# A change to a kernel

A Trainium2 kernel in raw Bass. Each change is traced through the code before it is run; then its result is given, and at the end why.

## The inputs

From the reference program:

~~~python
D_MODEL = 1024
BATCH = 1
SEQ = 512
DEPTH = 1
HEAD_DIM = 64
ROPE_THETA = 10000.0
EPS = 1e-6
ATTN_SCALE = HEAD_DIM ** -0.5
Q_BLOCK = 128
DSA_HEADS = 8
DSA_Q_RANK = 256
DSA_KV_RANK = 128
IDX_HEADS = 8
IDX_DIM = 64
IDX_SCALE = IDX_HEADS ** -0.5 * IDX_DIM ** -0.5
DSA_TOPK_MAX = 256
NSA_HEADS = 8
NSA_KV_HEADS = 2
NSA_GROUP = NSA_HEADS // NSA_KV_HEADS
CMP_BLOCK = 32
CMP_STRIDE = 16
SLC_BLOCK = 64
SLC_COUNT = 16
WINDOW = 512
FORCE_BONUS = 1e4
MIX_WIDTH = DSA_HEADS * HEAD_DIM + NSA_HEADS * HEAD_DIM
IN_SIZES = (DSA_Q_RANK, DSA_KV_RANK, IDX_DIM, IDX_HEADS,
            NSA_HEADS * HEAD_DIM, 3 * 2 * NSA_KV_HEADS * HEAD_DIM, NSA_HEADS * 3)
IN_WIDTH = sum(IN_SIZES)
MEM_LEN = 256
XATTN_HEADS = 4
XATTN_HEAD_DIM = 128
D_FF = 4 * D_MODEL
GRID_W = 64
CTX_LEN = 256
N_ADA = 6
HG_HEADS = 8
HG_DK = 128
HG_DV = 128
HG_CHUNK = 64
CONV_CH = 1024
CONV_K = 31
ATT_HEADS = 8
ATT_KV_HEADS = 4
ATT_GROUP = ATT_HEADS // ATT_KV_HEADS
HEAD_DIM_2 = 128
PEER_HEADS = 8
def setup_inputs(seed=0):
    out = dict(first_inputs(seed))
    for name, value in second_inputs(seed + 1).items():
        if name != "x":
            out[name + "_2"] = value
    return out
def setup_inputs(seed=0):
    import zlib
    import numpy as np
    out = dict(_drawn_inputs(seed))
    spreads = {}
    factors = {'dsa_ckv_g': 4.19,
     'dsa_qn_g': 6.202,
     'dsa_kn_g': 6.979,
     'nsa_qn_g': 6.222,
     'nsa_kn_g': 5.336,
     'norm2_g': 7.792,
     'mem_norm_g': 5.128,
     'xq_norm_g': 7.234,
     'xk_norm_g': 7.205,
     'norm3_g': 4.834,
     'conv_b_2': 60.778,
     'conv_ln_g_2': 19.187,
     'conv_ln_b_2': 19.49,
     'att_qn_g_2': 11.268}
    for name, (base, spread) in spreads.items():
        noise = np.random.default_rng([zlib.crc32(name.encode()), seed]).standard_normal(out[name].shape)
        drawn = base * np.exp(spread * noise) if base else spread * noise
        out[name] = __import__('jax').numpy.asarray(drawn.astype(out[name].dtype))
    for name, factor in factors.items():
        out[name] = (out[name] * factor).astype(out[name].dtype)
    return out
~~~

## The kernel

This version passes the check below. Parts that the changes do not touch are left out, as marked.

~~~python
from contextlib import ExitStack
import itertools
import numpy as np
import concourse.bass as bass
from concourse import mybir
F32 = mybir.dt.float32
U32 = mybir.dt.uint32
U8 = mybir.dt.uint8
ALU = mybir.AluOpType
ACT = mybir.ActivationFunctionType
AX = mybir.AxisListType.X
EPS = 1e-6
# ... lines 13 to 33 left out
    def step(self, *name):
        self.n += 1
        if name:
            self.named[name] = self.n
        return self.sem, 1
    def at(self, *name):
        return self.sem, self.named.get(name, 1) if not self.known else self.named[name]
# ... lines 41 to 54 left out
    P = property(lambda self: self.line("tensor"))
    A = property(lambda self: self.line("scalar"))
    V = property(lambda self: self.line("vector"))
# ... lines 58 to 65 left out
def drain(g, n):
    for _ in range(n):
        if next(g, 0) == 0:
            return
def build(nc, d, out):
    ctx = ExitStack()
    with ctx:
# ... lines 73 to 75 left out
        A = ctx.enter_context(nc.sbuf_tensor("arena", [128, NF], F32))
        LM = ctx.enter_context(nc.sbuf_tensor("lmask", [128, 15 * 128], U8))
        PS = ctx.enter_context(nc.psum_tensor("ps", [128, 8, 512], F32))
# ... lines 79 to 82 left out
        BANKS = tuple(range(8))
        user, turn, where = {}, {}, {}
        def bank(t, which, line, *name):
            k = turn.get(which, 0)
            turn[which] = k + 1
            b = which[k % len(which)]
            if b in user:
                t.wait_ge(*user[b][0].at(*user[b][1]))
            user[b] = (line, name)
            where[line, name] = b
            return b
        def held(line, *name):
            return where.get((line, name), 0)
        NSLOT = 3
        CTXP = (2, 4, 6, 3, 5, 7, 16, 17)
        ORDER = ([("w_in", c) for c in range(4)] + [("w_ada", c) for c in range(9)] + [("w_cmp", 0), ("w_cmp", 1)]
# ... lines 99 to 106 stand in the diff
        used = {}
        def panel(name, c=0):
            k = ORDER.index((name, c))
            n = 8 * 224 if (name, c) == ("w_in", 3) else 4096
            return A[:, (k % NSLOT) * 4096:(k % NSLOT) * 4096 + n]
        def w3(name, c=0, k=8):
            return panel(name, c).rearrange("p (k n) -> p k n", k=k)
        def loaded(name, c=0):
            k = ORDER.index((name, c))
            n = sum(ORDER[j][0] != "scratch" for j in range(k % NSLOT, k + 1, NSLOT))
            return slot_sem[k % NSLOT], 16 * n
        def done(name, c, line):
            used[name, c] = (line.sem, line.n)
        def before_slot(name, c=0):
            k = ORDER.index((name, c))
            return used.get(ORDER[k - NSLOT], (slot_sem[0], 1))
# ... lines 123 to 129 left out
        X = take(4096).rearrange("p (i n) -> p i n", i=4)
        HTf = take(4096)
        HT = HTf.rearrange("p (k n) -> p k n", k=8)
# ... lines 133 to 167 left out
        def trans_scalar(a, st, tag, dst, nt, nk=8, flip=0, g=None):
# ... lines 169 to 174 left out
        def trans_vector(v, st, tag, dst, nt, nk=8, flip=0, g=None):
# ... lines 176 to 183 left out
        def mm_tok(t, b, hT, nk, w, n, i):
            for k in range(nk):
                x = t.matmul(PS[:, b, 0:n], hT[:, k, i * 128:(i + 1) * 128], w[:, k, :], start=k == 0, stop=k == nk - 1)
            return x
# ... lines 188 to 213 left out
        def weights(s, first, last):
            for name, c in ORDER[first:last]:
# ... lines 216 to 220 left out
                s.dma_start(panel(name, c), d[name.rstrip("+")][c] if src is None else src
                            ).then_inc(slot_sem[ORDER.index((name, c)) % NSLOT], 16)
# ... lines 223 to 248 left out
        def proj_tensor(t):
            t.wait_ge(*n1.A.at("h", 7))
            t.wait_ge(*n1.V.at("h", 6))
            for c in range(4):
                n = proj_width(c)
                t.wait_ge(*loaded("w_in", c))
                for i in range(4):
                    f = 4 * c + i
                    b = bank(t, BANKS, pj.A if f % 2 else pj.V, "f", f)
                    mm_tok(t, b, HT, 8, w3("w_in", c), n, i).then_inc(*pj.P.step("f", f))
# ... lines 259 to 310 left out
            v.tensor_scalar(SS[:, 8:12], SS[:, 0:4], 1.0 / 256, EPS, ALU.mult, ALU.add).then_inc(*lp.V.step("va"))
# ... lines 312 to 685 left out
        s_cx, s_gl = sem("s_cx"), sem("s_gl")
# ... lines 687 to 834 left out
                        st.V.own(v).tensor_tensor(r[:, 3:4], u["part"], r[:, 3:4], ALU.mult).then_inc(*st.V.step())
# ... lines 836 to 1095 left out
        def xattn_tensor(t):
# ... lines 1097 to 1103 left out
            t.wait_ge(*loaded("w_xq"))
            for i in range(4):
                b = bank(t, BANKS, xa.A, "q", i)
                mm_tok(t, b, HT, 8, w3("w_xq"), 512, i).then_inc(*xa.P.step("q", i))
# ... lines 1108 to 1117 left out
        def xattn_scalar(a):
# ... lines 1119 to 1122 left out
            for i in range(4):
                a.wait_ge(*xa.P.at("q", i))
                a.activation(QX[:, i, :], PS[:, held(xa.A, "q", i), :], ACT.Copy).then_inc(*xa.A.step("q", i))
# ... lines 1126 to 1130 left out
        def xattn_gpsimd(g):
            for i in range(4):
                drain(head_norm_gpsimd(g, xa, i, 4, ST2), 10)
        def xattn_vector(v):
            for i in range(4):
                v.wait_ge(*xa.A.at("q", i))
                drain(head_norm_vector(v, xa, i, QX[:, i, :], 4, 128, pr("xqn"), SQf[:, 0:512], ST2), 10)
# ... lines 1138 to 1146 left out
        s_spill = sem("s_spill")
        def ffn_gpsimd(g):
# ... lines 1149 to 1152 left out
            g.dma_start(XS, X.rearrange("p i n -> p (i n)")).then_inc(s_spill, 16)
# ... lines 1154 to 1168 left out
        def ffn_tensor(t):
            wait_all(t, xo.V)
            for c in range(8):
                t.wait_ge(*loaded("w_ff_in", c))
                for a in range(4):
                    b = bank(t, BANKS, ff.A, "h", 4 * c + a)
                    mm_feat(t, b, HT, 8, w3("w_ff_in", c), a, 512).then_inc(*ff.P.step("h", 4 * c + a))
                done("w_ff_in", c, ff.P)
            t.wait_ge(*ff.V.at("h", 31))
            for c in range(2):
                for kk in range(4):
# ... lines 1180 to 1182 left out
                            modulated_tensor(t, X, 4, "mx", k)
                    t.wait_ge(*loaded("w_ff_out", 4 * c + kk))
# ... lines 1185 to 1195 left out
                modulated_tensor(t, X, 4, "mx", k)
# ... lines 1197 to 1204 left out
        def ffn_vector(v):
# ... lines 1206 to 1214 left out
            for k in range(4):
                modulated_vector(v, 4, HT, 0, "mx", k)
            add_x(1)
            for k in range(4, 8):
                modulated_vector(v, 4, HT, 0, "mx", k)
        top[0] = BASE
# ... lines 1221 to 1227 stand in the diff
        STG = A[:, NF - 1024:NF]
        asd = stage("aside")
        def aside_tensor(t):
            for j, f in enumerate(ASIDE):
                t.wait_ge(*loaded("w_in2", f))
                w = w3("w_in2", f)
                for i in range(4):
# ... lines 1235 to 1241 stand in the diff
                    x.then_inc(*asd.P.step(j, i))
                    done("w_in2", f, asd.P)
                    yield
        def aside_scalar(a):
            for j in range(NA):
                for i in range(4):
                    yield
                    if i % 2 == 0 and (i or j):
                        a.wait_ge(s_gd[j if i else j - 1], 16 if i else 32)
                    a.wait_ge(*asd.P.at(j, i))
                    a.activation(STG[:, 512 * (i % 2):512 * (i % 2) + 512], PS[:, held(asd.A, j, i), :], ACT.Copy
                                 ).then_inc(*asd.A.step(j, i))
                    yield
        def aside_gpsimd(g):
            for j in range(NA):
                for i in range(4):
                    yield
                    if i % 2:
                        g.wait_ge(*asd.A.at(j, i))
                        g.dma_start(GD[j, :, 512 * (i - 1):512 * (i + 1)], STG).then_inc(s_gd[j], 16)
                    yield
        Q, KF, KBk, BF, BB = [take(2048) for _ in range(5)]
        V = take(2048).rearrange("p (i n) -> p i n", i=4)
        TFo = top[0]
# ... lines 1266 to 1279 left out
        STf = A[:, TFo + 3072:TFo + 7168]
# ... lines 1281 to 1288 left out
        def c3(ap):
            return ap.rearrange("p (c t) -> p c t", t=128)
# ... lines 1291 to 1310 stand in the diff
                v.tensor_tensor(u[:, 15:527], u[:, 15:527], cv, ALU.mult).then_inc(*tap.V.step())
                tap.V.own(v).tensor_scalar(cv, u[:, 0:512], dw[:, k:k + 1], pr("cb")[:, k:k + 1], ALU.mult, ALU.add
                                           ).then_inc(*tap.V.step())
                yield
                for j in range(1, 31):
                    tap.V.own(v).scalar_tensor_tensor(out=cv, in0=u[:, j:j + 512], scalar=dw[:, 8 * j + k:8 * j + k + 1], in1=cv,
# ... lines 1317 to 1340 stand in the diff
            a.activation(lf, B, ACT.Abs).then_inc(*st.A.step())
            yield
# ... lines 1343 to 1370 left out
        class Beside:
            def __init__(self, *work):
                self.work = list(work)
            def steps(self, n):
                while n and self.work:
                    if next(self.work[0], 0) == 0:
                        self.work.pop(0)
                    else:
                        n -= 1
        LEVELS = [(dr, w) for dr in range(2) for w in (64, 32, 16, 8, 4, 2, 1)]
        ALLSTEPS = 10 ** 6
        def sides(ap, w):
            return ap.rearrange("p (n s t) -> p n s t", s=2, t=w)
        def hgrn_tensor(t, gq, fill):
# ... lines 1385 to 1389 left out
            t.wait_ge(*loaded("w_in2", gq))
            for f in range(4):
                b = bank(t, BANKS, st.V, "q", f)
                mm_feat(t, b, HT, 8, w3("w_in2", gq), f, 512).then_inc(*st.P.step("q", f))
            done("w_in2", gq, st.P)
            for dr in range(2):
                c = 2 + 2 * dr + gq
                t.wait_ge(*loaded("w_in2", c))
                for f in range(4):
                    b = bank(t, BANKS, st.A, "z", dr, f)
                    mm_feat(t, b, HT, 8, w3("w_in2", c), f, 512).then_inc(*st.P.step("z", dr, f))
                done("w_in2", c, st.P)
            c = 6 + gq
            t.wait_ge(*loaded("w_in2", c))
            for i in range(4):
# ... lines 1405 to 1412 stand in the diff
                nc_ = (2, 4)[part]
                n = 128 * nc_
                for dr in range(2):
                    t.wait_ge(*st.V.at("kd", part, dr))
                    for h in range(4):
                        fill(1 if gq == 0 else 0)
# ... lines 1419 to 1429 left out
            for hp in range(2):
                def blend(lv):
                    dr, w = LEVELS[lv]
                    W = sides(WL[lv % 4], w)[:, :, 1 - dr, :]
                    t.wait_ge(*st.V.at("wk", hp, lv))
                    for h in range(2):
# ... lines 1436 to 1440 left out
                        x.then_inc(*st.P.step("bl", hp, lv, h))
# ... lines 1442 to 1446 left out
                t.wait_ge(*st.V.at("dsum", hp))
                q2 = Q[:, 1024 * hp:1024 * hp + 1024]
                for h in range(2):
# ... lines 1450 to 1453 left out
                    x.then_inc(*st.P.step("dg", hp, h))
                t.wait_ge(*st.V.at("dg", hp, 1))
                t.wait_ge(*st.V.at("qf", hp))
                for h in range(2):
# ... lines 1458 to 1465 left out
                    x.then_inc(*st.P.step("o", hp, h))
                if hp == 0:
                    t.wait_ge(*st.A.at("o", 0, 1))
            c = 8 + gq
            t.wait_ge(*loaded("w_in2", c))
            for i in range(4):
                b = bank(t, BANKS, st.V, "g", i)
                mm_tok(t, b, HT, 8, w3("w_in2", c), 512, i).then_inc(*st.P.step("g", i))
            done("w_in2", c, st.P)
            t.wait_ge(*st.V.at("og", 3))
            trans_tensor(t, st, "ot", O3, 4, nk=4)
        def hgrn_scalar(a, gq, fill):
            st = hg[gq]
            if gq:
# ... lines 1480 to 1490 stand in the diff
                for f in range(4):
                    ps = PS[:, held(st.A, "z", dr, f), :]
# ... lines 1493 to 1514 stand in the diff
                    a.activation(el[dr], el[dr], ACT.Exp).then_inc(*st.A.step())
                    a.activation(kd[dr], kd[dr], ACT.Exp).then_inc(*st.A.step("kd", part, dr))
            for part in range(2):
                n = (256, 512)[part]
                for dr in range(2):
                    for h in range(4):
                        fill(1 if gq == 0 else 0)
                        a.wait_ge(*st.P.at("kt", part, dr, h))
                        a.activation(KDT[h % 2][:, 0:n], PS[:, held(st.A, "kt", part, dr, h), 0:n], ACT.Copy
                                     ).then_inc(*st.A.step("kt", part, dr, h))
            for hp in range(2):
                for lv in range(14):
# ... lines 1527 to 1532 stand in the diff
                for h in range(2):
                    hh = 2 * hp + h
                    a.wait_ge(*st.P.at("o", hp, h))
                    a.activation(O3[:, :, 128 * hh:128 * hh + 128], tiles(PS[:, held(st.A, "o", hp, h), :]), ACT.Copy
                                 ).then_inc(*st.A.step("o", hp, h))
            for i in range(4):
                a.wait_ge(*st.P.at("g", i))
                a.activation(KF[:, 512 * i:512 * i + 512], PS[:, held(st.V, "g", i), :], ACT.Sigmoid).then_inc(*st.A.step("g", i))
            if gq == 0:
                a.wait_ge(s_spill, 16)
            trans_scalar(a, st, "ot", OX2[:, 4 * gq:4 * gq + 4, :], 4, nk=4)
        def hgrn_gpsimd(g, gq, fill):
            st = hg[gq]
            if gq:
# ... lines 1547 to 1558 stand in the diff
            st = hg[gq]
            if gq:
# ... lines 1561 to 1579 stand in the diff
                beside.steps(ALLSTEPS)
            def decay(part, dr, B, kd, el):
                edge = 127 if dr == 0 else 0
# ... lines 1583 to 1587 left out
            def states(part, dr, el):
                nc_ = (2, 4)[part]
                order = list(range(nc_)) if dr == 0 else list(range(nc_))[::-1]
# ... lines 1591 to 1617 left out
            for hp in range(2):
                sl = slice(1024 * hp, 1024 * hp + 1024)
                q2, kd2, b2 = Q[:, sl], (KF[:, sl], KBk[:, sl]), (BF[:, sl], BB[:, sl])
# ... lines 1621 to 1626 stand in the diff
                    v.wait_ge(*st.A.at("we", hp, lv))
                    v.tensor_tensor(Wb[:, :, dr, :], Wb[:, :, dr, :], Kb[:, :, dr, :], ALU.mult).then_inc(*st.V.step())
                    v.tensor_tensor(Wb[:, :, 1 - dr, :], Wb[:, :, 1 - dr, :], Qb[:, :, 1 - dr, :], ALU.mult).then_inc(*st.V.step("wk", hp, lv))
                def settle(lv):
                    dr, w = LEVELS[lv]
                    m = sides(LM[:, 128 * lv:128 * lv + 128], w)[:, :, 1 - dr, :].unsqueeze(1).broadcast_to([128, 4, 64 // w, w])
                    for h in range(2):
                        o4 = P3[:, h, :, :].rearrange("p c (n s t) -> p c n s t", s=2, t=w)[:, :, :, 1 - dr, :]
                        d4 = PS[:, held(st.V, "set", hp, lv, h), 0:256].rearrange("p (c n t) -> p c n t", c=4, t=w)
                        v.wait_ge(*st.P.at("bl", hp, lv, h))
                        st.V.own(v).copy_predicated(o4, m, d4).then_inc(*st.V.step("set", hp, lv, h))
                for lv, (dr, w) in enumerate(LEVELS):
                    Wb, Bb = sides(WL[lv % 4], w), sides(b2[dr], w)
                    nb = 1024 // (2 * w)
                    ref = (Bb[:, :, 0, w - 1:w] if dr == 0 else Bb[:, :, 1, 0:1]).broadcast_to([128, nb, w])
                    if lv > 3:
                        v.wait_ge(*st.P.at("bl", hp, lv - 4, 1))
                    v.tensor_tensor(Wb[:, :, dr, :], ref, Bb[:, :, dr, :], ALU.subtract).then_inc(*st.V.step())
                    v.tensor_tensor(Wb[:, :, 1 - dr, :], Bb[:, :, 1 - dr, :], ref, ALU.subtract).then_inc(*st.V.step("wd", hp, lv))
                    if lv:
# ... lines 1647 to 1652 stand in the diff
                v.tensor_tensor(WL[0], kd2[0], kd2[1], ALU.add).then_inc(*st.V.step("dsum", hp))
                settle(13)
                m = LM[:, 128 * 14:128 * 15].unsqueeze(1).broadcast_to([128, 4, 128])
                for h in range(2):
                    v.wait_ge(*st.P.at("dg", hp, h))
                    st.V.own(v).copy_predicated(P3[:, h, :, :], m, c3(PS[:, held(st.V, "dg", hp, h), :])).then_inc(*st.V.step("dg", hp, h))
                v.wait_ge(*st.A.at("qf", hp))
                for j in range(2):
                    v.tensor_tensor(QFB[j], QFB[j], q2, ALU.mult).then_inc(*st.V.step("qf", hp))
# ... lines 1662 to 1669 left out
            if gq == 0:
                v.wait_ge(s_spill, 16)
# ... lines 1672 to 1680 left out
        MU, RSD, SGf = MSf[:, 0:512], MSf[:, 512:1024], MSf[:, 1024:3072]
        QAf, KAf, VAf = [take(n) for n in (4096, 3072, 3072)]
        STa = take(64)
        QA = QAf.rearrange("p (i n) -> p i n", i=4)
        KA, VA = [a_.rearrange("p (i n) -> p i n", i=6) for a_ in (KAf, VAf)]
        OX2f = X.rearrange("p i n -> p (i n)")
        TMPf = UPf[:, 0:4096]
        QT = CVf.rearrange("p (i h n) -> p i h n", i=4, h=8)
        KTT = MSf.rearrange("p (h n) -> p h n", h=4)
# ... lines 1690 to 1696 stand in the diff
                g.wait_ge(s_gd[4 + 2 * br + c], 32)
                g.dma_start(GATE[br][c], GD[4 + 2 * br + c]).then_inc(s_sg[c], 16)
        def merge_scalar(a, st, br):
            for c in range(2):
                a.wait_ge(s_sg[c], 16 * (br + 1))
                a.activation(GATE[br][c], GATE[br][c], ACT.Sigmoid).then_inc(*st.A.step("gate", br, c))
        def merge_tensor(t, st, br, src, hook=None):
            for c in range(2):
                t.wait_ge(*loaded(MERGE[br], c))
                for i in range(4):
                    b = bank(t, BANKS, st.V, "m", br, c, i)
                    mm_tok(t, b, src, 8, w3(MERGE[br], c), 512, i).then_inc(*st.P.step("m", br, c, i))
                done(MERGE[br], c, st.P)
        def merge_vector(v, st, br, hook=None):
            for c in range(2):
                g3 = GATE[br][c].rearrange("p (i n) -> p i n", i=4)
                v.wait_ge(*st.A.at("gate", br, c))
                for i in range(4):
                    o, ps = MIX[:, i, 512 * c:512 * c + 512], PS[:, held(st.V, "m", br, c, i), :]
                    v.wait_ge(*st.P.at("m", br, c, i))
                    if br == 0:
                        v.tensor_tensor(o, g3[:, i, :], ps, ALU.mult).then_inc(*st.V.step("m", br, c, i))
                    else:
                        v.tensor_tensor(g3[:, i, :], g3[:, i, :], ps, ALU.mult).then_inc(*st.V.step("m", br, c, i))
                        st.V.own(v).tensor_tensor(o, o, g3[:, i, :], ALU.add).then_inc(*st.V.step("mix", br, c, i))
                    if hook:
                        hook()
# ... lines 1724 to 1739 left out
        def conv_scalar(a):
# ... lines 1741 to 1750 left out
            for k in range(8):
                a.wait_ge(*mx.V.at("cn", k))
                a.activation(OX2[:, k, :], CV[:, k, :], ACT.Sigmoid).then_inc(*mx.A.step("cs", k))
# ... lines 1754 to 1757 left out
        def conv_vector(v):
            yield
            v.wait_ge(*mx.P.at("mu"))
            v.tensor_scalar(MU, PS[:, held(mx.V, "mu"), :], 1.0 / 1024, None, ALU.mult).then_inc(*mx.V.step("mu"))
            mx.V.own(v)
            for k in range(8):
                v.tensor_tensor(CV[:, k, :], CV[:, k, :], MU, ALU.subtract).then_inc(*mx.V.step("cd", k))
                if k % 4 == 3:
                    yield
            yield
            v.wait_ge(*mx.P.at("var"))
            v.tensor_scalar(RSD, PS[:, held(mx.V, "var"), :], 1.0 / 1024, EPS, ALU.mult, ALU.add).then_inc(*mx.V.step("var"))
            yield
            v.wait_ge(*mx.A.at("sqrt"))
            v.reciprocal(RSD, RSD).then_inc(*mx.V.step())
            for k in range(8):
                mx.V.own(v).tensor_tensor(CV[:, k, :], CV[:, k, :], RSD, ALU.mult).then_inc(*mx.V.step())
                mx.V.own(v).tensor_scalar(CV[:, k, :], CV[:, k, :], pr("clg")[:, k:k + 1], pr("clb")[:, k:k + 1], ALU.mult, ALU.add
                                          ).then_inc(*mx.V.step("cn", k))
                if k % 2:
                    yield
            for k in range(8):
                v.wait_ge(*mx.A.at("cs", k))
                v.tensor_tensor(CV[:, k, :], CV[:, k, :], OX2[:, k, :], ALU.mult).then_inc(*mx.V.step("cv", k))
                if k % 4 == 3:
                    yield
        def rope2(v, x, nh, i):
# ... lines 1785 to 1792 left out
            v.tensor_tensor(h, x1, cos, ALU.mult).then_inc(*mx.V.step())
            mx.V.own(v)
# ... lines 1795 to 1802 stand in the diff
                yield
            for i in range(4):
# ... lines 1805 to 1819 left out
        def mix_tensor(t):
            wait_all(t, hg[1].V, hg[1].A)
# ... lines 1822 to 1842 stand in the diff
            trans_tensor(t, mx, "kt", KA[:, 0:4, :], 4, nk=4)
            trans_tensor(t, mx, "kc", KA[:, 4:6, :], 2, nk=4)
            t.wait_ge(*mx.V.at("rope", 8, 3))
            trans_tensor(t, mx, "qt", QA, 4)
        def mix_scalar(a):
            wait_all(a, hg[1].V, hg[1].P)
            merge_scalar(a, mx, 0)
            norm = conv_scalar(a)
            a.wait_ge(*mx.P.at("m", 0, 1, 3))
# ... lines 1852 to 1868 stand in the diff
            trans_scalar(a, mx, "kc", KTT[:, :, 512:768], 2, nk=4)
            for h in range(1, 8, 2):
                a.wait_ge(*mx.P.at("qt", h))
# ... lines 1872 to 1885 stand in the diff
            merge_vector(v, mx, 1, lambda: drain(prep, 4))
            drain(prep, ALLSTEPS)
# ... lines 1888 to 1894 left out
        def mix_gpsimd(g):
            wait_all(g, hg[1].V, hg[1].A, hg[1].P)
            for k, n in ((0, 16), (1, 16), (2, 96)):
                g.wait_ge(s_cv[k], n)
# ... lines 1899 to 1904 stand in the diff
            for _ in range(8):
                made.append(1)
                drain(prep, 3)
            g.wait_ge(*mx.V.at("cv", 7))
            merge_gpsimd(g, 1)
            drain(prep, ALLSTEPS)
        SB3 = [QAf[:, 768 * j:768 * j + 768] for j in range(3)]
        RW3 = [QAf[:, 2304 + 8 * j:2312 + 8 * j] for j in range(4)]
        PT3 = [QAf[:, 2560 + 768 * j:3328 + 768 * j] for j in range(2)]
        OA = OX2f.rearrange("p (i n) -> p i n", i=4)
        a2 = stage("attn2")
        def o_a(qt, h):
            return lambda a, ps, ri: a.activation(OA[:, qt, 128 * h:128 * h + 128], ps, ACT.Copy, scale=ri)
        units3 = [dict(q=QT[:, qt, h, :], k=KTT[:, h // 2, :], S=768, mask=None, by="A", part=None,
                       v=[VA[:, a_, 128 * (h // 2):128 * (h // 2) + 128] for a_ in range(6)], out=o_a(qt, h))
# ... lines 1920 to 1959 left out
        def pairs_scalar(a, p, tag, dst):
            for g in range(len(pairs(p))):
                a.wait_ge(*tl.P.at(tag, p, g))
                a.activation(dst[:, 512 * g:512 * g + 512], PS[:, held(tl.A, tag, p, g), :], ACT.Copy).then_inc(*tl.A.step(tag, p, g))
# ... lines 1964 to 1974 left out
        def tail_tensor(t, p, asked):
# ... lines 1976 to 1978 left out
            for c in range(2):
                t.wait_ge(*loaded(w_name("w_at", p), c))
                for n, i in enumerate(P):
                    b = bank(t, PBANKS[p], tl.V, "m", p, c, i)
                    mm_tok(t, b, by_feature(AOT[p]), 8, w3(w_name("w_at", p), c), 512, n).then_inc(*tl.P.step("m", p, c, i))
# ... lines 1984 to 1987 left out
            yield from pairs_tensor(t, p, "mx", lambda i: MIX[:, i, :])
            for i in P:
                for c in range(2):
                    t.wait_ge(*loaded(w_name("w_o2", p), c))
                    b = bank(t, PBANKS[p], tl.V, "o", p, c, i)
                    mm_tok(t, b, by_feature(MXT[p]), 8, w3(w_name("w_o2", p), c), 512, P.index(i)).then_inc(*tl.P.step("o", p, c, i))
# ... lines 1994 to 2006 left out
            for c in range(4):
                t.wait_ge(*loaded(w_name("w_pq", p), c))
# ... lines 2009 to 2029 left out
        def tail_scalar(a, p, asked):
            P = PARTS[p]
            for i in P:
                a.wait_ge(s_gate[i], 32)
                a.activation(GATES[i], GATES[i], ACT.Sigmoid).then_inc(*tl.A.step("gate", i))
# ... lines 2035 to 2042 left out
            for i in P:
                for g in range(2):
                    a.wait_ge(*tl.P.at("ht", i, g))
                    a.activation(by_feature(HTT[p])[:, 4 * g:4 * g + 4, 128 * P.index(i):128 * P.index(i) + 128],
                                 tiles(PS[:, held(tl.A, "ht", i, g), :]), ACT.Copy).then_inc(*tl.A.step("ht", i, g))
                    yield
            yield from gap(p)
            for c in range(4):
                if p == 0:
                    a.wait_ge(*tl.P.at("q", p, c))
                    a.activation(QP0[c], PS[:, held(tl.A, "q", p, c), :], ACT.Copy).then_inc(*tl.A.step("q", p, c))
                    asked.append((p, c))
                    yield
                else:
                    for f in range(4 * c, 4 * c + 4):
                        a.wait_ge(*tl.P.at("q", p, f))
                        a.activation(QP1[f], PS[:, held(tl.A, "q", p, f), 0:384], ACT.Copy).then_inc(*tl.A.step("q", p, f))
# ... lines 2060 to 2328 left out
        def in_order(e, part, select, gather=lambda n: None, behind=1):
# ... lines 2330 to 2348 left out
            drain(others, ALLSTEPS)
# ... lines 2350 to 2363 left out
        def rows_scalar(a):
            for f in in_order(a, tail_scalar, lambda *x: select_scalar(a, *x)):
                if f:
                    tab, i, j = f
                    if tab == "pu" and j % BL == BL - 1:
                        a.wait_ge(*pe.V.at("poly", i, j // BL))
                        a.activation(T3, T3, ACT.Sigmoid, scale=2.0 * 0.7978845608028654).then_inc(*pe.A.step("gelu", i, j // BL))
                    if tab == "pv":
# ... lines 2372 to 2375 left out
                        a.activation(DG[n % 4], ID, ACT.Copy, scale=GS[i][:, j:j + 1]).then_inc(*pe.A.step("dg", n))
# ... lines 2377 to 2380 left out
        def rows_gpsimd(g):
# ... lines 2382 to 2406 left out
            for f in in_order(g, tail_gpsimd, select, gather):
# ... lines 2408 to 2411 left out
                if f == ("pv", 0, 24):
                    g.wait_ge(*tl.V.at("tt", 3))
                    g.wait_ge(*tl.P.at("ht", 3, 1))
                    for dst, r in zip((LATE[0], LATE[2], LATE[3], LATE[4], LATE[5]), (3, 4, 5, 6, 7)):
                        g.dma_start(dst, d["rows"][:, 1024 * r:1024 * r + 1024]).then_inc(s_late, 16)
# ... lines 2417 to 2465 left out
        def beside_attention(work):
            left = itertools.islice(work, FIRST + BESIDE)
            def f(j):
                if j >= HOOK:
                    drain(left, 4 if j < HOOK + FIRST // 4 else 2)
            return f
        FIRST = 2 * len(pairs(0)) + 2 + 2 + 4 + 2 + 4
        def tail_program_tensor(t):
# ... lines 2474 to 2476 left out
            drain(work, ALLSTEPS)
        def tail_program_scalar(a):
# ... lines 2479 to 2481 left out
            drain(work, ALLSTEPS)
        def tail_program_vector(v):
# ... lines 2484 to 2486 left out
            drain(work, ALLSTEPS)
        def tail_program_gpsimd(g):
            rows_load(g)
            drain(rows_gpsimd(g), ALLSTEPS)
        def tensor_program(t):
# ... lines 2492 to 2499 left out
            xattn_tensor(t)
            xo_tensor(t)
# ... lines 2502 to 2508 stand in the diff
        def scalar_program(a):
            norm1_scalar(a)
# ... lines 2511 to 2517 left out
            xattn_scalar(a)
            pn_scalar(a, xo)
# ... lines 2520 to 2526 stand in the diff
        def vector_program(v):
            norm1_vector(v)
# ... lines 2529 to 2533 left out
            pn_vector(v, ow, pr("n2"), HT)
            xattn_vector(v)
            pn_vector(v, xo, pr("n3"), HT)
# ... lines 2537 to 2541 left out
        def gpsimd_program(g):
# ... lines 2543 to 2549 left out
            drain(memory_gpsimd(g), 100)
            pn_gpsimd(g, ow)
            xattn_gpsimd(g)
            pn_gpsimd(g, xo)
# ... lines 2554 to 2560 stand in the diff
        def sync_program(s):
            first_loads(s)
# ... lines 2563 to 2695 left out
~~~

## The check

Each version is built for the chip and then run in the instruction-level simulator with its race detector on. The run must end, and the outputs must be finite and agree with the reference within bounds. A version can fail by a data race, a semaphore race, a deadlock, NaN or inf, wrong values, a read of memory that it has not written, or a refusal by the build. The simulator fills memory that was never written with NaN and refuses most reads of bytes that still belong to an earlier tile.

## Change 1, to the kernel above

~~~diff
--- before.py
+++ after.py
@@ -99,8 +99,8 @@
                  + [("w_ada", c) for c in range(9, 12)] + [("w_in2+", c) for c in CTXP] + [("scratch", 0), ("w_xk", 0), ("w_xv", 0), ("w_out", 0), ("w_out", 1),
                                                            ("w_xq", 0), ("w_xo", 0)]
                  + [("w_ff_in", c) for c in range(8)] + [("w_ff_out", c) for c in range(8)]
-                 + [("w_in2", c) for c in (0, 2, 4, 6, 12, 13, 10, 11, 18, 8, 1, 3, 5, 7, 19, 20, 21, 22, 23, 9)]
-                 + [("w_hg", 0), ("w_hg", 1)] + [("w_in2", c) for c in (16, 17, 14, 15)]
+                 + [("w_in2", c) for c in (0, 2, 4, 6, 12, 10, 13, 11, 18, 19, 8, 1, 3, 5, 7, 20, 21, 22, 23, 16, 17, 9)]
+                 + [("w_hg", 0), ("w_hg", 1)] + [("w_in2", c) for c in (14, 15)]
                  + [("w_cv", 0), ("w_cv", 1)]
                  + [(n + again, c) for again in ("", "+") for n, m in (("w_at", 2), ("w_o2", 2), ("w_pq", 4)) for c in range(m)])
         slot_sem = [sem(f"s_weights{i}") for i in range(NSLOT)]
@@ -1221,7 +1221,7 @@
         W0 = top[0]
         OX2 = X.rearrange("p i n -> p (i n)").rearrange("p (k n) -> p k n", k=8)
         LNT = -87.33654475055310898
-        ASIDE = [12, 13, 10, 11] + list(range(18, 24))
+        ASIDE = [12, 10, 13, 11] + list(range(18, 24)) + [16, 17]
         NA = len(ASIDE)
         GD = nc.dram_tensor("aside", (NA, 128, 2048), F32, kind="Internal").ap()
         s_gd = [sem(f"s_gd{j}") for j in range(NA)]
@@ -1235,7 +1235,7 @@
                     b = bank(t, (6, 7), asd.A, j, i)
                     il = slice(128 * i, 128 * i + 128)
                     for k in range(8):
-                        l, r = (w[:, k, il], HT[:, k, :]) if f < 18 else (HT[:, k, il], w[:, k, :])
+                        l, r = (w[:, k, il], HT[:, k, :]) if f < 16 else (HT[:, k, il], w[:, k, :])
                         x = t.matmul(PS[:, b, :], l, r, start=k == 0, stop=k == 7)
                         if k == 3:
                             yield
@@ -1291,20 +1291,23 @@
         CVD = nc.dram_tensor("conv", (128, 4096), F32, kind="Internal").ap()
         s_cv = [sem(f"s_cv{k}") for k in range(3)]
         s_tap = [sem(f"s_tap{k}") for k in range(6)]
-        TAPU = [A[:, TFo + 1054 * j:TFo + 1054 * j + 542] for j in range(6)]
-        TAPC = [A[:, TFo + 1054 * j + 542:TFo + 1054 * j + 1054] for j in range(6)]
+        TAPO = [NSLOT * 4096 + 2048] * 2 + [TFo + 1054 * j for j in range(6)]
+        TAPU = [A[:, o:o + 542] for o in TAPO]
+        TAPC = [A[:, o + 542:o + 1054] for o in TAPO]
         tap = stage("taps")
-        def taps_scalar(a):
-            for k in range(8):
+        def taps_scalar(a, tiles_):
+            for k in tiles_:
                 a.wait_ge(s_tap[k % 6], 32 * (k // 6 + 1))
-                a.activation(TAPC[k % 6], TAPC[k % 6], ACT.Sigmoid).then_inc(*tap.A.step("gate", k))
+                a.activation(TAPC[k], TAPC[k], ACT.Sigmoid).then_inc(*tap.A.step("gate", k))
                 for _ in range(31):
                     yield
-        def taps_vector(v):
+        def taps_vector(v, tiles_):
             dw = pr("dw")
-            for k in range(8):
-                u, cv = TAPU[k % 6], TAPC[k % 6]
-                if k < 6:
+            for k in tiles_:
+                u, cv = TAPU[k], TAPC[k]
+                if k == 0:
+                    v.wait_ge(s_spill, 16)
+                if k != 1:
                     v.memset(u[:, 0:15], 0.0).then_inc(*tap.V.step())
                     v.memset(u[:, 527:542], 0.0).then_inc(*tap.V.step())
                 v.wait_ge(*tap.A.at("gate", k))
@@ -1317,24 +1320,20 @@
                                                       op0=ALU.mult, op1=ALU.add).then_inc(*tap.V.step("conv", k))
                     yield
         def taps_fetch(g, k):
-            if k > 5:
-                g.wait_ge(s_cv[k - 6], 16)
-                g.wait_ge(*tap.V.at("conv", k - 6))
-            g.wait_ge(s_gd[k // 4], 32)
-            g.wait_ge(s_gd[2 + k // 4], 32)
+            if k == 0:
+                g.wait_ge(s_spill, 16)
+            if k == 1:
+                g.wait_ge(s_cv[0], 16)
+                g.wait_ge(*tap.V.at("conv", 0))
+            j = 2 * (k // 4)
+            g.wait_ge(s_gd[j], 32)
+            g.wait_ge(s_gd[j + 1], 32)
             cut = slice(512 * (k % 4), 512 * (k % 4) + 512)
-            g.dma_start(TAPC[k % 6], GD[k // 4, :, cut]).then_inc(s_tap[k % 6], 16)
-            g.dma_start(TAPU[k % 6][:, 15:527], GD[2 + k // 4, :, cut]).then_inc(s_tap[k % 6], 16)
+            g.dma_start(TAPC[k], GD[j, :, cut]).then_inc(s_tap[k % 6], 16)
+            g.dma_start(TAPU[k][:, 15:527], GD[j + 1, :, cut]).then_inc(s_tap[k % 6], 16)
         def taps_put(g, k):
             g.wait_ge(*tap.V.at("conv", k))
-            g.dma_start(CVD[:, 512 * k:512 * k + 512], TAPC[k % 6]).then_inc(s_cv[min(k, 2)], 16)
-        def taps_gpsimd(g):
-            for k in range(6):
-                taps_fetch(g, k)
-            for k in range(5):
-                taps_put(g, k)
-                if k < 2:
-                    taps_fetch(g, 6 + k)
+            g.dma_start(CVD[:, 512 * k:512 * k + 512], TAPC[k]).then_inc(s_cv[min(k, 2)], 16)
         def log_scalar(a, st, r):
             dr, part, B, lf = LOGS[r]
             a.wait_ge(*st.A.at("z", dr, 3) if part else st.A.at("zc", dr))
@@ -1405,8 +1404,7 @@
                 b = bank(t, BANKS, st.A, "v", i)
                 mm_tok(t, b, HT, 8, w3("w_in2", c), 512, i).then_inc(*st.P.step("v", i))
             done("w_in2", c, st.P)
-            if gq:
-                fill(16)
+            fill(16 if gq else 8)
             t.wait_ge(*st.A.at("v", 3))
             t.wait_ge(s_gl, 48 * (gq + 1))
             for part, kd, v3 in ((0, KDc, Vc3), (1, KDx, V)):
@@ -1480,11 +1478,11 @@
                 wait_all(a, hg[0].V, hg[0].P)
             else:
                 wait_all(a, ff.V, ff.P, xo.V)
-            beside = Beside(taps_scalar(a)) if gq else Beside()
+            beside = Beside(taps_scalar(a, range(2, 8))) if gq else Beside()
             for f in range(4):
                 a.wait_ge(*st.P.at("q", f))
                 a.activation(Q[:, 512 * f:512 * f + 512], PS[:, held(st.V, "q", f), :], ACT.Sigmoid).then_inc(*st.A.step("q", f))
-                beside.steps(10 if gq else 2)
+                beside.steps(8 if gq else 2)
             for dr, kk, zz, kkc, zzc in ((0, KF, BF, KFc, BFc), (1, KBk, BB, KBc, BBc)):
                 a.wait_ge(s_gl, 48 * (gq + 1))
                 a.activation(kkc, zzc, ACT.Sigmoid, scale=-1.0).then_inc(*st.A.step("zc", dr))
@@ -1493,22 +1491,25 @@
                     a.wait_ge(*st.P.at("z", dr, f))
                     a.activation(kk[:, 512 * f:512 * f + 512], ps, ACT.Sigmoid, scale=-1.0).then_inc(*st.A.step())
                     a.activation(zz[:, 512 * f:512 * f + 512], ps, ACT.Copy).then_inc(*st.A.step("z", dr, f))
-                    beside.steps(17 if gq else 4)
+                    beside.steps(13 if gq else 4)
                 if gq == 0:
                     beside.work += [log_scalar(a, st, 2 * dr), log_scalar(a, st, 2 * dr + 1)]
             for i in range(4):
                 a.wait_ge(*st.P.at("v", i))
                 a.activation(V[:, i, :], PS[:, held(st.A, "v", i), :], ACT.Copy).then_inc(*st.A.step("v", i))
-                beside.steps(15 if gq else 4)
-            beside.steps(ALLSTEPS)
+                beside.steps(12 if gq else 4)
             if gq:
-                fill(16)
+                beside.steps(ALLSTEPS)
+                fill(8)
                 a.wait_ge(*tap.V.end())
                 a.wait_ge(s_cv[0], 16)
                 a.wait_ge(s_cv[1], 16)
                 a.wait_ge(s_cv[2], 96)
                 beside.work += [log_scalar(a, st, r) for r in range(4)]
-                beside.steps(ALLSTEPS)
+            for _ in range(8):
+                beside.steps(4)
+                fill(1)
+            beside.steps(ALLSTEPS)
             for part, kd, el in ((0, KDc, ELc), (1, KDx, ELx)):
                 for dr in range(2):
                     a.wait_ge(*st.V.at("df", part, dr))
@@ -1527,6 +1528,8 @@
                     a.wait_ge(*st.V.at("wd", hp, lv))
                     a.activation(WL[lv % 4], WL[lv % 4], ACT.Exp).then_inc(*st.A.step("we", hp, lv))
                     fill(1)
+                    if gq == 0 and (hp, lv) in ((0, 0), (0, 13)):
+                        drain(taps_scalar(a, (lv // 13,)), 1)
                 a.wait_ge(*st.P.at("dg", hp, 1))
                 for j, B in enumerate((BF, BB)):
                     a.activation(QFB[j], B[:, 1024 * hp:1024 * hp + 1024], ACT.Exp).then_inc(*st.A.step("qf", hp))
@@ -1547,12 +1550,20 @@
                 wait_all(g, hg[0].V, hg[0].A, hg[0].P)
                 for c, dst in ((3, BFc), (5, BBc), (7, Vc)):
                     kept(g, c, dst)
-                taps_gpsimd(g)
-                fill(16)
-                for k in range(5, 8):
+                for k in range(2, 8):
+                    taps_fetch(g, k)
+                for k in range(2, 8):
                     taps_put(g, k)
-            fill(16 if gq == 0 else 0)
-            fill(28)
+                    fill((0, 0, 0, 2, 6, 36)[k - 2])
+            else:
+                fill(24)
+                taps_fetch(g, 0)
+                fill(11)
+                taps_put(g, 0)
+                taps_fetch(g, 1)
+                fill(13)
+                taps_put(g, 1)
+                fill(4)
             for _ in head_norm_gpsimd(g, st, "o", 16, STx):
                 pass
         def hgrn_vector(v, gq):
@@ -1561,19 +1572,19 @@
                 wait_all(v, hg[0].P, hg[0].A)
             else:
                 wait_all(v, ff.P, ff.A)
-            beside = Beside(taps_vector(v)) if gq else Beside()
+            beside = Beside(taps_vector(v, range(2, 8))) if gq else Beside()
             for f in range(4):
                 o = Q[:, 512 * f:512 * f + 512]
                 v.wait_ge(*st.A.at("q", f))
                 v.tensor_tensor(o, o, PS[:, held(st.V, "q", f), :], ALU.mult).then_inc(*st.V.step("q", f))
-                beside.steps(10 if gq else 2)
+                beside.steps(8 if gq else 2)
             for dr in range(2):
                 for f in range(4):
-                    beside.steps(17 if gq else 4)
+                    beside.steps(13 if gq else 4)
                 if gq == 0:
                     beside.work += [log_vector(v, st, 2 * dr), log_vector(v, st, 2 * dr + 1)]
             for i in range(4):
-                beside.steps(15 if gq else 4)
+                beside.steps(12 if gq else 4)
             beside.steps(ALLSTEPS)
             if gq:
                 beside.work += [log_vector(v, st, r) for r in range(4)]
@@ -1621,6 +1632,7 @@
                 if hp:
                     v.wait_ge(*st.P.at("o", 0, 1))
                 st.V.own(v).memset(PTf, 0.0).then_inc(*st.V.step())
+                conv = taps_vector(v, (hp,))
                 def weigh(lv):
                     dr, w = LEVELS[lv]
                     Wb, Kb, Qb = sides(WL[lv % 4], w), sides(kd2[dr], w), sides(q2, w)
@@ -1647,6 +1659,8 @@
                         weigh(lv - 1)
                     if lv > 2:
                         settle(lv - 3)
+                    if gq == 0 and 0 < lv < 12:
+                        drain(conv, 3)
                 weigh(13)
                 settle(11)
                 settle(12)
@@ -1690,7 +1704,7 @@
         s_cvl = sem("s_cvl")
         s_sg = [sem("s_sg0"), sem("s_sg1")]
         mx = stage("mix")
-        GATE = [(SGf, KAf[:, 0:2048]), (SGf, OX2f[:, 0:2048])]
+        GATE = [(SGf, QAf[:, 0:2048]), (SGf, OX2f[:, 0:2048])]
         MERGE = ("w_hg", "w_cv")
         def merge_gpsimd(g, br):
             for c in range(2):
@@ -1795,8 +1809,7 @@
             v.tensor_tensor(x0, e, f, ALU.subtract).then_inc(*mx.V.step())
             v.tensor_tensor(x1, g, h, ALU.add).then_inc(*mx.V.step("rope", nh, i))
         def prepare_vector(v, made):
-            v.wait_ge(*mx.A.at("ka", 3))
-            v.wait_ge(s_gl, 128)
+            v.wait_ge(s_gl, 160)
             yield from head_norm_vector(v, mx, "k", KAf, 24, 128, pr("akn"), TMPf[:, 0:3072], STa)
             for i in range(4):
                 rope2(v, KA[:, i, :], 4, i)
@@ -1822,21 +1835,15 @@
             merge_tensor(t, mx, 0, OX2)
             norm = conv_tensor(t)
             next(norm)
-            for tag, c in (("ka", 16), ("va", 17)):
-                t.wait_ge(*loaded("w_in2", c))
-                for i in range(4):
-                    b = bank(t, BANKS, mx.A, tag, i)
-                    mm_tok(t, b, HT, 8, w3("w_in2", c), 512, i).then_inc(*mx.P.step(tag, i))
-                    drain(norm, 1 + i % 2)
-                done("w_in2", c, mx.P)
-            drain(norm, ALLSTEPS)
             for i in range(4):
                 for c in range(2):
                     t.wait_ge(*loaded("w_in2", 14 + c))
                     b = bank(t, BANKS, mx.A, "qa", i, c)
                     mm_tok(t, b, HT, 8, w3("w_in2", 14 + c), 512, i).then_inc(*mx.P.step("qa", i, c))
                     done("w_in2", 14 + c, mx.P)
-            t.wait_ge(s_gl, 128)
+                    drain(norm, 1)
+            drain(norm, ALLSTEPS)
+            t.wait_ge(s_gl, 160)
             t.wait_ge(*mx.V.at("cv", 7))
             merge_tensor(t, mx, 1, CV)
             t.wait_ge(*mx.V.at("rope", 4, 3))
@@ -1852,17 +1859,13 @@
             next(norm)
             a.wait_ge(*mx.V.at("m", 0, 1, 3))
             a.wait_ge(s_gd[NA - 1], 32)
-            for tag, buf in (("ka", KA), ("va", VA)):
-                for i in range(4):
-                    a.wait_ge(*mx.P.at(tag, i))
-                    a.activation(buf[:, i, :], PS[:, held(mx.A, tag, i), :], ACT.Copy).then_inc(*mx.A.step(tag, i))
-                    drain(norm, 1 + i % 2)
-            drain(norm, ALLSTEPS)
             for i in range(4):
                 for c in range(2):
                     a.wait_ge(*mx.P.at("qa", i, c))
                     a.activation(QA[:, i, 512 * c:512 * c + 512], PS[:, held(mx.A, "qa", i, c), :], ACT.Copy
                                  ).then_inc(*mx.A.step("qa", i, c))
+                    drain(norm, 1)
+            drain(norm, ALLSTEPS)
             merge_scalar(a, mx, 1)
             a.wait_ge(*mx.V.at("mix", 1, 1, 3))
             trans_scalar(a, mx, "kt", KTT[:, :, 0:512], 4, nk=4)
@@ -1872,14 +1875,10 @@
                 a.activation(QT[:, :, h, :], tiles(PS[:, held(mx.A, "qt", h), :]), ACT.Copy, scale=128 ** -0.5).then_inc(*mx.A.step("qt", h))
         def mix_vector(v):
             wait_all(v, hg[1].P, hg[1].A)
-            merge_vector(v, mx, 0)
-            norm = conv_vector(v)
-            next(norm)
-            for _ in range(12):
-                drain(norm, 1)
-            drain(norm, ALLSTEPS)
             made = []
             prep = prepare_vector(v, made)
+            merge_vector(v, mx, 0, lambda: drain(prep, 1))
+            drain(conv_vector(v), ALLSTEPS)
             for _ in range(8):
                 made.append(1)
                 drain(prep, 3)
@@ -1899,6 +1898,9 @@
             g.dma_start(CVf, CVD).then_inc(s_cvl, 16)
             kept(g, 16, KAf[:, 2048:3072])
             kept(g, 17, VAf[:, 2048:3072])
+            for j, dst in ((NA - 2, KAf), (NA - 1, VAf)):
+                g.wait_ge(s_gd[j], 32)
+                g.dma_start(dst[:, 0:2048], GD[j]).then_inc(s_gl, 16)
             merge_gpsimd(g, 0)
             made = []
             prep = prepare_gpsimd(g, made)
@@ -2502,7 +2504,7 @@
             ffn_tensor(t)
             aside = aside_tensor(t)
             for gq in range(2):
-                part = itertools.islice(aside, 4 * NA)
+                part = itertools.islice(aside, (52, 44)[gq])
                 hgrn_tensor(t, gq, lambda n: drain(part, n))
             mix_tensor(t)
             tail_program_tensor(t)
@@ -2520,7 +2522,7 @@
             ffn_scalar(a)
             aside = aside_scalar(a)
             for gq in range(2):
-                part = itertools.islice(aside, 4 * NA)
+                part = itertools.islice(aside, (52, 44)[gq])
                 hgrn_scalar(a, gq, lambda n: drain(part, n))
             mix_scalar(a)
             tail_program_scalar(a)
@@ -2554,7 +2556,7 @@
             ffn_gpsimd(g)
             aside = aside_gpsimd(g)
             for gq in range(2):
-                part = itertools.islice(aside, 4 * NA)
+                part = itertools.islice(aside, (52, 44)[gq])
                 hgrn_gpsimd(g, gq, lambda n: drain(part, n))
             mix_gpsimd(g)
             tail_program_gpsimd(g)
~~~

### Trace

1. Hunks in order.
   - ORDER: w_in2 sequence becomes 0, 2, 4, 6, 12, 10, 13, 11, 18, 19, 8, 1, 3, 5, 7, 20, 21, 22, 23, 16, 17, 9, then w_hg, then 14, 15 (three weight slots).
   - ASIDE: 12 entries [12, 10, 13, 11, 18..23, 16, 17], so NA = 12; GD and s_gd grow with it.
   - aside_tensor: the operand swap threshold falls from 18 to 16.
   - Taps: TAPU/TAPC become eight entries, tiles 0 and 1 at column 14336, 2 to 7 at TFo; the generators take a tile range; fetch and put are regrouped.
   - hgrn_tensor: fill(8) for gq 0, fill(16) for gq 1, after the v panel.
   - hgrn_scalar, hgrn_gpsimd, hgrn_vector: new step counts, taps 0 and 1 placed in the level loop of gq 0.
   - GATE[0][1] moves from KAf to QAf.
   - Mix stage: the ka/va matmuls go; two loads from GD fill KA and VA, s_gl target 128 becomes 160.
   - Programs: islice limits 52 and 44 in place of 4 * NA.

2. Operand swap. For f = 16, 17 the code now takes `(HT[:, k, il], w[:, k, :])`, which is what the removed `mm_tok(t, b, HT, 8, ...)` used. The layout is token by feature in both, with NA - 2 and NA - 1 being 16 and 17. This agrees.

3. Size of one aside step. In aside_tensor each i gives one yield at `if k == 3: yield` and one after `done("w_in2", f, asd.P)`. So there are 2 per i, 8 per panel, 96 in all; 52 + 44 = 96. In aside_scalar each i also yields twice, the work lying between the first and second yield. Step 2u does the work of unit u (1-based), and unit u is (j, i) = ((u-1)//4, (u-1)%4).

4. Question: which panels do the 52 steps of gq 0 touch? 52 / 8 = 6.5. Steps 1 to 48 cover j = 0..5, f = 12, 10, 13, 11, 18, 19. Steps 49 to 52 belong to j = 6, and ASIDE[6] = 20. The former limit was 40 = 5 panels exactly, 12, 13, 10, 11, 18, and the former ORDER put those five before 8. The new limit cuts into a seventh.

5. Are 52 steps really taken in gq 0? On ScalarE the printed fills are 8 (`for _ in range(8): ... fill(1)`), 16 in the kt loop (2 parts, 2 directions, 4 heads), and 28 in the level loop (2 hp, 14 lv). 8 + 16 + 28 = 52. GpSimd agrees: 24 + 11 + 13 + 4 = 52. TensorE prints 8 + 16; its level-loop fills lie in lines left out. The scalar count alone is enough for the next step.

6. First scalar trips: step 2 waits on asd.P (0, 0). A middle one: step 24, before the level loop, does (2, 3). The level loop holds steps 25 to 52; hp = 1, lv = 0 is step 39, hp = 1, lv = 11 is step 50. Step 50 is unit 25, (j, i) = (6, 0). There ScalarE runs `a.wait_ge(*asd.P.at(j, i))` for f = 20.

7. What must precede that matmul? `t.wait_ge(*loaded("w_in2", f))` with f = 20. Positions inside the w_in2 list: 19 is 9, 8 is 10, 1 is 11, 3 is 12, 5 is 13, 7 is 14, 20 is 15. Positions 9, 12 and 15 share one of the three slots. So before_slot for 20 returns the use of ORDER[k - 3], which is w_in2 3. The wait itself inside `weights` is in lines left out; before_slot, used and done exist to provide it.

8. When is w_in2 3 used? `c = 2 + 2 * dr + gq` gives 3 only for gq = 1, dr = 0. Its `done("w_in2", c, st.P)` comes after hgrn_tensor(t, 0) has ended. w_in2 8, also ahead of 20, is used at the end of gq 0 by `c = 8 + gq`.

9. TensorE case one: its level-loop fills match, 28. Then step 49 is issued in hp = 1 of gq 0, and `loaded("w_in2", 20)` blocks the queue. The load of 20 needs the matmuls on panel 3, which stand later on the same queue. The Trainium skill says that MATMULs start and complete in program order, so no later matmul can pass the wait. The cycle is TensorE to sync queue to TensorE.

10. Case two: TensorE takes fewer steps in gq 0 and leaves (6, 0) to gq 1. ScalarE then stands at step 50, hp = 1, lv = 11. The activation with `step("we", hp, lv)` for lv = 12 and 13 comes after it on a strict FIFO queue. VectorE's weigh(12) runs `v.wait_ge(*st.A.at("we", hp, lv))`, and TensorE's blend has `t.wait_ge(*st.V.at("wk", hp, lv))`. TensorE therefore cannot leave gq 0 either. This closes the same ring through ScalarE and VectorE.

11. Could the extra steps be swallowed? `itertools.islice(aside, (52, 44)[gq])` allows exactly 52, and drain stops only at exhaustion. Nothing caps at 48.

12. Tap tiles 0 and 1. The generator yields 1 + 30 = 31 times; `drain(conv, 3)` for lv 1 to 11 offers 33, so each tile finishes inside its hp. GpSimd fetches tile 0 after 24 steps, when GD 0 and 1 (12 and 10) are due by step 16; it fetches tile 1 after 35, with tile 0's put and `tap.V.at("conv", 0)` in front. Tile 1 omits the memset, and the borders zeroed by tile 0 stay, since the fetch writes 15:527 and the taps write only 15:527 and cv. No fault here.

13. s_tap sharing: k = 0 and 6 use s_tap[0], targets 32 and 64; k = 1 and 7 use s_tap[1] likewise. The first pair completes in gq 0 and is awaited by ScalarE before the second is fetched. The shared column range 14336 to 15390 is guarded by s_spill on both VectorE and GpSimd; where X starts depends on lines left out.

14. Mix stage. s_gl: 96 from the two gq, 32 from the two kept loads and 32 from the new ones is 160, which matches. The removed `mx.A.at("ka", 3)` wait is replaced by `v.wait_ge(s_gl, 160)`. GATE[0][1] now sits in QAf, and the qa copies into QA follow `a.wait_ge(*mx.V.at("m", 0, 1, 3))`, so the gate has been read first.

15. Weighing. The riskiest-looking buffer moves close on printed lines. The ring in steps 6 to 10 does not: panel 20 is demanded in gq 0, but its slot is released only by panel 3 in gq 1. It is certain on every schedule, and comes before the mix stage. The forecast is a deadlock, whether the build finds it or the simulator stops.

Verdict before the run: it deadlocks (chance of passing: 4 in 100).

### Result

The version deadlocked.

~~~text
DeadlockException: Deadlock detected!
simulate(): machine quiescent with 19 timeline(s) still parked — deadlock:
  core 0 I-10410: parked on SemWait { wait: SyncWait { sync_type: semaphore, id: 216, ant_name: Some("aside_tensor"), wait_mode: sem_ge_imm, wait_value: Some(25), wait_reg: None }, receive_overhead_ns: 8 }
  core 0 I-15517: parked on SemWait { wait: SyncWait { sync_type: semaphore, id: 214, ant_name: Some("hgrn0_scalar"), wait_mode: sem_ge_imm, wait_value: Some(93), wait_reg: None }, receive_overhead_ns: 7 }
[cut]
~~~

## Trying a fix

Steps 6 to 10 found this. `aside_tensor` at 25 is unit (6, 0), panel 20, awaited by ScalarE; the wait for `hgrn0_scalar` at 93 is likely VectorE's for a later `we`. The list is cut. Gq 0 must stop after 48 steps, and gq 1 take 48.

~~~diff
--- before.py
+++ after.py
@@ -1405,5 +1405,5 @@
                 mm_tok(t, b, HT, 8, w3("w_in2", c), 512, i).then_inc(*st.P.step("v", i))
             done("w_in2", c, st.P)
-            fill(16 if gq else 8)
+            fill(20 if gq else 8)
             t.wait_ge(*st.A.at("v", 3))
             t.wait_ge(s_gl, 48 * (gq + 1))
@@ -1501,5 +1501,5 @@
             if gq:
                 beside.steps(ALLSTEPS)
-                fill(8)
+                fill(12)
                 a.wait_ge(*tap.V.end())
                 a.wait_ge(s_cv[0], 16)
@@ -1555,5 +1555,5 @@
                 for k in range(2, 8):
                     taps_put(g, k)
-                    fill((0, 0, 0, 2, 6, 36)[k - 2])
+                    fill((0, 0, 0, 2, 6, 40)[k - 2])
             else:
                 fill(24)
@@ -2505,5 +2505,5 @@
             aside = aside_tensor(t)
             for gq in range(2):
-                part = itertools.islice(aside, (52, 44)[gq])
+                part = itertools.islice(aside, 48)
                 hgrn_tensor(t, gq, lambda n: drain(part, n))
             mix_tensor(t)
@@ -2523,5 +2523,5 @@
             aside = aside_scalar(a)
             for gq in range(2):
-                part = itertools.islice(aside, (52, 44)[gq])
+                part = itertools.islice(aside, 48)
                 hgrn_scalar(a, gq, lambda n: drain(part, n))
             mix_scalar(a)
@@ -2557,5 +2557,5 @@
             aside = aside_gpsimd(g)
             for gq in range(2):
-                part = itertools.islice(aside, (52, 44)[gq])
+                part = itertools.islice(aside, 48)
                 hgrn_gpsimd(g, gq, lambda n: drain(part, n))
             mix_gpsimd(g)
~~~

Gq 0 ends with panel 19, whose slot then takes panel 3. Gq 1 needs 48 steps: ScalarE has 12 + 8 + 28, GpSimd 2 + 6 + 40, TensorE 20 plus likely 28. ScalarE's four added steps wait only for `s_gd[6]` at 32, which GpSimd's first 8 steps supply before `taps_put` of tile 7. The risk is a left-out count, or a fault in the reordered mix stage that the deadlock hid. Passing is more likely than not. Chance of passing: 72 in 100.

The patched version passed the check.

The run confirms that 48 steps a half end the wait for panel 20, with outputs in bounds; the patched version was not run on a chip. It cures the cycle and keeps the twelve aside panels. It gives up beginning panel 20 in gq 0: four steps move to gq 1, and GpSimd's `fill(4)` there does nothing. TensorE's 28 level fills were a guess at left-out lines, and naming VectorE's `we` wait as the second parked one was a guess from a cut message. ScalarE's four added steps do not wait only for `s_gd[6]`: they also run `a.wait_ge(*asd.P.at(j, i))` for units (7, 0) and (7, 1), which TensorE's `fill(20)` supplies. Panel 19 is the last aside panel of gq 0, not its last panel: TensorE still uses panel 8 after it. The three raised fills were not tested one by one.

## Why change 1 failed

A panel can be loaded only after the last use of the panel three places before it in ORDER, so a half may ask only for panels whose slot is freed before that use in the queues' order. The rule comes from the slot reuse in `before_slot`, whose call is left out. Before the change, `4 * NA` with NA = 10 gave 40 steps, five whole panels, all listed ahead of panel 8. A chip would hang too: the Trainium skill's page on debugging hangs names unsatisfiable semaphore waits as a cause (not run).

The trace in hindsight. Steps 6 to 8 decided it, and they hold: the message's 25 bears out the unit that step 6 counted. Step 7 rested on the left-out slot wait and step 9 on left-out TensorE fills; step 10 covered the other case, and the result does not tell the two apart. That the patched version passes with `fill(20)` suggests 28 level fills on TensorE, since 20 + 28 is 48. The passing run also bears out steps 12 to 14, with the point that step 13 left open, for the simulator only, since those lines stand in the patched version.

To carry over. When a change moves a budget of interleaved work between two phases, turn the budget into units and check that the panel which held each unit's weight slot before is used up ahead of that unit, and not only in the later phase.
